# A change to a kernel

A Trainium2 kernel in raw Bass. Each change is traced through the code before it is run; then its result is given, and at the end why.

## The inputs

From the reference program:

~~~python
D_MODEL = 1024
BATCH = 1
SEQ = 256
DEPTH = 1
N_META = 16
CONV_CH = D_MODEL
CONV_WIDTH = 31
RET_HEADS = 4
RET_DK = 256
RET_DV = 512
RET_CHUNK = 128
ROPE_BASE = 10000.0
COLS_CONV = 2 * CONV_CH
COLS_Q = RET_HEADS * RET_DK
COLS_K = RET_HEADS * RET_DK
COLS_V = RET_HEADS * RET_DV
COLS_G = RET_HEADS * RET_DV
COLS_GATE = 2 * D_MODEL
PROJ_COLS = COLS_CONV + COLS_Q + COLS_K + COLS_V + COLS_G + COLS_GATE
N_EXPERTS = 32
TOP_K = 4
D_EXPERT = D_MODEL
SWIGLU_LIMIT = 7.0
SWIGLU_ALPHA = 1.702
EXPERT_BLOCK = 128
EPS = 1e-5
kernel_name = "hybrid_conv_retention_moe_block"
_drawn_inputs = setup_inputs
def setup_inputs(seed: int = 0) -> dict:
    key = jax.random.key(seed)
    ks = jax.random.split(key, 24)
    f32 = jnp.float32
    nrm = lambda k, shape, scale: jax.random.normal(k, shape, f32) * scale
    gain = lambda k, shape: 1.0 + 0.02 * jax.random.normal(k, shape, f32)
    return {
        "x": jax.random.normal(ks[0], (BATCH, SEQ, D_MODEL), f32),
        "meta_tokens": nrm(ks[1], (N_META, D_MODEL), 1.0),
        "norm_mix_w": gain(ks[2], (DEPTH, D_MODEL)),
        "w_in": nrm(ks[3], (DEPTH, D_MODEL, PROJ_COLS), D_MODEL ** -0.5),
        "conv_dw_w": nrm(ks[4], (DEPTH, CONV_WIDTH, CONV_CH), CONV_WIDTH ** -0.5),
        "conv_dw_b": nrm(ks[5], (DEPTH, CONV_CH), 0.02),
        "conv_ln_w": gain(ks[6], (DEPTH, CONV_CH)),
        "conv_ln_b": nrm(ks[7], (DEPTH, CONV_CH), 0.02),
        "w_conv_out": nrm(ks[8], (DEPTH, CONV_CH, D_MODEL), CONV_CH ** -0.5),
        "b_conv_out": nrm(ks[9], (DEPTH, D_MODEL), 0.02),
        "ret_gn_w": gain(ks[10], (DEPTH, RET_HEADS * RET_DV)),
        "w_ret_out": nrm(ks[11], (DEPTH, RET_HEADS * RET_DV, D_MODEL), (RET_HEADS * RET_DV) ** -0.5),
        "w_mix_out": nrm(ks[12], (DEPTH, D_MODEL, D_MODEL), D_MODEL ** -0.5),
        "norm_ffn_w": gain(ks[13], (DEPTH, D_MODEL)),
        "w_router": nrm(ks[14], (DEPTH, D_MODEL, N_EXPERTS), D_MODEL ** -0.5),
        "b_router": nrm(ks[15], (DEPTH, N_EXPERTS), 0.01),
        "w_gate_up": nrm(ks[16], (DEPTH, N_EXPERTS, D_MODEL, 2 * D_EXPERT), D_MODEL ** -0.5),
        "b_gate_up": nrm(ks[17], (DEPTH, N_EXPERTS, 2 * D_EXPERT), 0.02),
        "w_down": nrm(ks[18], (DEPTH, N_EXPERTS, D_EXPERT, D_MODEL), D_EXPERT ** -0.5),
        "b_down": nrm(ks[19], (DEPTH, N_EXPERTS, D_MODEL), 0.02),
        "norm_final_w": gain(ks[20], (D_MODEL,)),
    }
def setup_inputs(seed=0):
    import zlib
    import numpy as np
    out = dict(_drawn_inputs(seed))
    spreads = {}
    factors = {'b_gate_up': 5.497, 'b_down': 6.367, 'norm_final_w': 2.958}
    for name, (base, spread) in spreads.items():
        noise = np.random.default_rng([zlib.crc32(name.encode()), seed]).standard_normal(out[name].shape)
        drawn = base * np.exp(spread * noise) if base else spread * noise
        out[name] = __import__('jax').numpy.asarray(drawn.astype(out[name].dtype))
    for name, factor in factors.items():
        out[name] = (out[name] * factor).astype(out[name].dtype)
    return out
~~~

## The kernel

This version passes the check below. Parts that the changes do not touch are left out, as marked.

~~~python
from contextlib import ExitStack
import concourse.bass as bass
from concourse import mybir
F32 = mybir.dt.float32
I32 = mybir.dt.int32
U32 = mybir.dt.uint32
R32 = mybir.dt.float32r
BF16 = mybir.dt.bfloat16
ALU = mybir.AluOpType
ACT = mybir.ActivationFunctionType
AX_X = mybir.AxisListType.X
P = 128
D = 1024
KC = D // P
META = 16
REAL = 256
TT = REAL // P
TALL = META + REAL
TAPS = 31
PADL = TAPS - 1 - META
HEADS = 4
DK = 256
DV = 512
VC = DV // P
UNIT = 256
HID = 512
NE = 32
TOPK = 4
SLOTS = 64
MAXB = 48
LOADS = 12
AHEAD = 4
PLACES = 16
FIXED = 28
KEPT = 24
HW = KC * UNIT // 2
HS = 4
Y3 = KC * REAL + 256
IN_RET = 8 * TAPS - 9
EPS = 1e-5
LIMIT = 7.0
ALPHA = 1.702
TAP0, LNW, LNB, BCO, GNW, FNW = 0, 256, 264, 272, 280, 296
NPAR = 304
class Chain:
    def __init__(self, eng, sem):
        self.eng, self.sem, self.base, self.n = eng, sem, 0, 0
    def did(self, ins):
        ins.then_inc(self.sem, 1)
        self.n += 1
    def wait(self, back=0):
        self.eng.wait_ge(self.sem, self.base + (self.n - back))
    def enter(self, i, per):
        self.start, self.per = self.base + self.n, per
        self.base, self.n = i * per + self.start, 0
    def leave(self, trips):
        assert self.n == self.per, (self.n, self.per)
        self.base, self.n = self.start + trips * self.per, 0
def build_block(nc, a, out):
    with ExitStack() as ctx:
        def sb(name, shape, dt=F32):
            return ctx.enter_context(nc.sbuf_tensor(name, shape, dt))
        def sem(name):
            return ctx.enter_context(nc.semaphore(name))
        pb = ctx.enter_context(nc.psum_tensor("pb", [P, 8, 512], F32))
# ... lines 66 to 87 left out
        before = sb("before", [P, P])
# ... lines 89 to 110 left out
        def pair_of(rows, n):
            views = [parts[0:rows, pair_at[0] + c * n:pair_at[0] + (c + 1) * n] for c in range(2)]
            pair_at[0] += 2 * n
            return views
# ... lines 115 to 122 left out
        at = [0]
        def tmp(*shape):
            n = 1
            for s in shape:
                n *= s
            v = flat[:, at[0]:at[0] + n]
            at[0] += n
            assert at[0] <= n_scratch
            if len(shape) == 2:
                v = v.rearrange("p (a b) -> p a b", a=shape[0])
            return v
# ... lines 134 to 171 left out
        at[0] = 3072
# ... lines 173 to 223 left out
        min_rdy, clip_rdy, sig_rdy, prod_rdy, act_rdy = (
            sem(n) for n in ("min_rdy", "clip_rdy", "sig_rdy", "prod_rdy", "act_rdy"))
        turned, at_rdy = sem("turned"), sem("at_rdy")
        down_done, y_rdy, scat_done = sem("down_done"), sem("y_rdy"), sem("scat_done")
        ght_done, gslot_rdy, hotT_rdy = sem("ght_done"), sem("gslot_rdy"), sem("hotT_rdy")
        hot_rdy, gathered, xt_rdy = sem("hot_rdy"), sem("gathered"), sem("xt_rdy")
        gh_rdy, sel_rdy, sel_used, slot_step = sem("gh_rdy"), sem("sel_rdy"), sem("sel_used"), sem("slot_step")
        zeroed, b3_step, x3_rdy, xr_rdy = sem("zeroed"), sem("b3_step"), sem("x3_rdy"), sem("xr_rdy")
# ... lines 232 to 235 left out
        def expert_src(e, of, i):
            if isinstance(e, int):
                return of[e, i, :, :]
            return of[bass.ds(e, 1), i, :, :].rearrange("o p n -> p (o n)")
        UC = D // UNIT
        U_A, U_B = 0, UC
        U_Q, U_K, U_V, U_G, U_GA, U_GB = 2 * UC, 3 * UC, 4 * UC, 6 * UC, 8 * UC, 9 * UC
        GATE0 = 2 * UC + 6 * HEADS
        RET0, CONV0 = GATE0 + 2 * UC, GATE0 + 3 * UC
        LRET, LCONV, LMIX = RET0, RET0 + 2 * UC, RET0 + 3 * UC
        def place(u):
            s = (u + 4) % 6
            return s, sum(1 for v in range(u + 1) if (v + 4) % 6 == s)
        def bank_sems(f):
            return (b_full, b_free) if f % 2 else (a_full, a_free)
        def m_raw(u, c):
            s = place(u)[0]
            return ring[:, s, :, :].rearrange("p a b -> p (a b)")[:, c * HW:(c + 1) * HW]
        def place_at(n, count=1):
            if n < 4:
                return split_w[:, n * 2 * D:(n + count) * 2 * D]
            if n < 8:
                return late_w[:, (n - 4) * 2 * D:(n - 4 + count) * 2 * D]
            first = n_scratch - 4 * D + (n - 8) * 2 * D
            return work[:, first:first + count * 2 * D]
        def kept_at(part):
            if part < 2:
                return kept[:, part * 2 * D:(part + 1) * 2 * D]
            return (cv, hw)[part - 2][:, :, :].rearrange("p a b -> p (a b)")
# ... lines 265 to 267 left out
        def _(sp):
            def load(u, src, col):
                s = place(u)[0]
                if u >= 6:
                    before_ = u - 6
                    if before_ < LMIX:
                        sp.wait_ge(m_lo, 2 * before_ + 2)
                sp.dma_start(ring[:, s, :, :].rearrange("p a b -> p (a b)"), src[col, :, :]).then_inc(landed[s], 16)
            def four(i, e):
                b = (i - 1) // 3
                of, q = ((w_dn, 0), (w_gu, 1), (w_gu, 0))[i % 3] if i else (w_gu, 0)
                x = e + (b + 1 if i % 3 == 2 else b) if i else 0
                sp.dma_start(place_at(4 * (i % 4), 4), expert_src(x, of, q)).then_inc(e_in[i % 4], 16)
            def pair_of_four(i, e, half):
                b = (i - 1) // 3
                of, q = ((w_dn, 0), (w_gu, 1), (w_gu, 0))[i % 3]
                x = e + (b + 1 if i % 3 == 2 else b)
                sp.dma_start(place_at(4 * (i % 4) + 2 * half, 2),
                             expert_src(x, of, q)[:, half * 4 * D:(half + 1) * 4 * D]).then_inc(e_in[i % 4], 16)
            def used(i):
                return 4 * i + 4
            def keep(part):
                e = (KEPT - 1) // 3
                sp.dma_start(kept_at(part), expert_src(e, w_dn, 0)[:, part * 2 * D:(part + 1) * 2 * D]).then_inc(kept_in[part], 16)
            def later_pair(n, e, of, i):
                sp.dma_start(place_at(AHEAD + n, 2), expert_src(e, of, i // 4)[:, i % 4 * 2 * D:(i % 4 + 2) * 2 * D]).then_inc(l_in[n // 2], 16)
# ... lines 294 to 298 left out
            def half_unit(c, done):
                sp.dma_start(m_raw(0, c), w_in[U_B, :, c * HW:(c + 1) * HW]).then_inc(done, 16)
# ... lines 301 to 356 left out
            for half in range(2):
                sp.wait_ge(mix_done, 6 + 2 * half)
                pair_of_four(3, 0, half)
            sp.wait_ge(xr_rdy, 2)
            sp.dma_start(nwb, a["norm_final_w"].rearrange("(o n) -> o n", o=1)[0:1, :]
                         .to_broadcast([P, D])).then_inc(nwb_in, 16)
# ... lines 363 to 365 left out
            for i in range(4, 7):
# ... lines 367 to 369 left out
                if i == 4:
                    sp.wait_ge(gathered, 1)
                    sp.wait_ge(xr_rdy, 4)
                    keep(3)
            for i in range(7, unrolled):
# ... lines 375 to 387 left out
            def reload(b, n, e, of, j):
                sp.wait_ge(w_used, LOADS * b + (FIXED * LOADS - 2 * AHEAD + n + 2))
                later_pair(n, e, of, j)
# ... lines 391 to 402 left out
            reload(rounds, 4, el, w_dn, 0)
            sp.wait_ge(w_used, LOADS * rounds + (FIXED * LOADS - 2 * AHEAD + 6 + 2))
            for i in range(2):
                sp.dma_start(place_at(AHEAD + 6 + i), expert_src(el, w_dn, 0)[:, (2 + i) * 2 * D:(3 + i) * 2 * D]).then_inc(end_in[i], 16)
# ... lines 407 to 412 left out
        def _(pool):
# ... lines 414 to 422 left out
            pool.iota(iota_s[:, :], [[1, SLOTS]], base=1, channel_multiplier=0,
                      allow_small_or_imprecise_dtypes=True).then_inc(consts, 1)
            pool.iota(iota_e[:, :], [[1, NE]], base=0, channel_multiplier=0,
                      allow_small_or_imprecise_dtypes=True).then_inc(consts, 1)
            pool.iota(iota_b[:, :], [[1, MAXB]], base=0, channel_multiplier=0,
                      allow_small_or_imprecise_dtypes=True).then_inc(consts, 1)
            pool.memset(upad[:, :, 0:PADL], 0.0).then_inc(consts, 1)
            pool.memset(sg[:, :, :], 0.0).then_inc(consts, 1)
            pool.memset(yn[:, :, :], 0.0).then_inc(yn_done, 1)
            pool.memset(stat[:, 18:20], 0.0).then_inc(rope_done, 1)
            def rsqrt(o, v, n):
                return pool.tensor_tensor(o, v, mhalf[0:v.shape[0], 0:1].to_broadcast([v.shape[0], n]), ALU.pow)
# ... lines 435 to 449 left out
            pool.wait_ge(mix_done, 2 * UC)
            pool.memset(ysb, 0.0).then_inc(y_rdy, 1)
            pool.memset(hotT, 0.0).then_inc(hotT_rdy, 1)
            pool.wait_ge(lgt, TT)
            pool.memset(hg, 0.0).then_inc(min_rdy, 1)
            pool.memset(hu, 0.0).then_inc(clip_rdy, 1)
            for t in range(TT):
                pool.wait_ge(sq_done, 7 + t)
# ... lines 458 to 461 left out
        def _(pe):
            def copyT(o, i, n):
                return pe.transpose(o, i, ident[0:n, 0:n])
            def keep_busy(n, bank):
                for _ in range(n):
                    pe.matmul(pb[:, bank, 0:P], ident[:, :], ident[:, :], start=True, stop=True, skip_group_check=True)
# ... lines 468 to 527 left out
            def turn_y(h1):
                pe.wait_ge(yn_done, 2 * h1 - 1)
                for c in range(VC):
                    for t in range(TT):
                        ins = copyT(pb[:, 4 + 3 * (c // 2), (c % 2) * REAL + t * P:(c % 2) * REAL + (t + 1) * P],
                                    yn[:, t, c * P:(c + 1) * P], P)
                    ins.then_inc(yt_done, 1)
            with pe.Fori(0, HEADS) as h:
# ... lines 536 to 565 left out
                pe.matmul(pb[:, 6, :], sM[ROW2:ROW2 + META, P:REAL], vM[ROW2:ROW2 + META, :], start=True, stop=False)
                pe.matmul(pb[:, 5, :], sA[:, 0:P], vsb[:, 0, :], start=False, stop=True).then_inc(y_done, 1)
                pe.matmul(pb[:, 6, :], sA[:, P:REAL], vsb[:, 0, :], start=False, stop=False)
                pe.wait_ge(s_done, 4 * h + 4)
                pe.matmul(pb[:, 6, :], sB[:, 0:P], vsb[:, 1, :], start=False, stop=True).then_inc(y_done, 1)
            for g in range(UC):
                split_project(2 * GATE0 + 4 * g + 1, 0, g + 17, 0, META, a_free, a_full)
# ... lines 573 to 575 left out
            def all_channels(bank, n, done):
                pe.wait_ge(csum_done, n)
                pe.matmul(pb[:, bank, 0:REAL], ones[:, :], csum, start=True, stop=True).then_inc(done, 1)
            pe.wait_ge(ylo_done, HEADS)
            for r in range(UC):
# ... lines 581 to 583 left out
                for i in range(2):
                    u = LRET + 2 * r + i
                    for c in range(2):
# ... lines 587 to 601 left out
                        if r == 2 and i == 1 and c == 0:
                            pe.wait_ge(lnd_done, 1)
                            pe.matmul(pb[:, 4, 0:REAL], ones[:, :], lnd, start=True, stop=True).then_inc(sum3, 1)
                if r == 0:
                    all_channels(5, 1, sum1)
# ... lines 607 to 627 left out
            def turn_h2(t, half):
                pe.wait_ge(h2_done, 2 * t + half + 1)
                for k in range(4 * half, 4 * half + 4):
                    ins = copyT(pb[:, 4 + 2 * t + half, (k % 4) * P:(k % 4 + 1) * P], hx[:, t, k * P:(k + 1) * P], P)
                ins.then_inc(x2t, 1)
            def router(t, half):
                pe.wait_ge(x2e, 2 * t + half + 1)
                for k in range(4 * half, 4 * half + 4):
                    ins = pe.matmul(pb[:, 4 + 2 * t, 0:NE], xn2T[:, k, t * P:(t + 1) * P], wr[:, k, :],
                                    start=(k == 0), stop=(k == KC - 1))
                if half:
                    ins.then_inc(lgt, 1)
            def gather_first(t, bank, half):
                pe.wait_ge(xf_rdy, t + 1)
                pe.wait_ge(hot_rdy, t + 1)
                for k in range(4 * half, 4 * half + 4):
                    ins = pe.matmul(pb[:, bank, k * SLOTS:(k + 1) * SLOTS], hw[:, t, k * P:(k + 1) * P], hot1[:, t, :],
                                    start=True, stop=True)
                return ins
            pe.wait_ge(a_free, 50)
            for t in range(TT):
                if t:
                    pe.wait_ge(b_free, 50)
                for n in range(UC):
                    s, use = place(LMIX + n)
                    pe.wait_ge(landed[s], 16 * use)
                    for k in range(KC):
                        if t == 0 and n == 0 and k in (0, KC - 2):
                            pe.wait_ge(merged, KC if k else KC - 2)
                        if t and n == 3 and k == KC - 2:
                            pe.wait_ge(route, 1)
                            pe.matmul(pb[:, 0, 0:NE], before[:, :], mask[:, 0, :], start=True, stop=True,
                                      skip_group_check=True).then_inc(rank_done, 1)
                        ins = pe.matmul(pb[:, 2 * t + n // 2, n % 2 * UNIT:(n % 2 + 1) * UNIT], yret[:, k, t * P:(t + 1) * P],
                                        ring[:, s, k, :], start=(k == 0), stop=(k == KC - 1))
# ... lines 663 to 675 left out
            gather_first(0, 5, 1).then_inc(first_done, 1)
            pe.matmul(pb[:, 1, 0:NE], ones[:, :], mask[:, 0, :], start=True, stop=False)
            keep_busy(3, 2)
            pe.wait_ge(route, 2)
            pe.matmul(pb[:, 1, 0:NE], before[:, :], mask[:, 1, :], start=False, stop=True).then_inc(rank_done, 1)
            pe.matmul(pb[:, 0, NE:2 * NE], ones[:, :], mask[:, 0, :], start=True, stop=False, skip_group_check=True)
            pe.matmul(pb[:, 0, NE:2 * NE], ones[:, :], mask[:, 1, :], start=False, stop=True,
                      skip_group_check=True).then_inc(rank_done, 1)
            gather_first(1, 3, 0).then_inc(first_done, 1)
            gather_first(1, 7, 1).then_inc(gathered, 1)
            def gather():
                for k in range(KC):
                    for n in range(3 * TT):
                        ins = pe.matmul(pb[:, 7, k * SLOTS:(k + 1) * SLOTS], x3[:, n % 3, n // 3, k * P:(k + 1) * P],
                                        onehot[:, n // 3, :], start=(n == 0), stop=(n == 3 * TT - 1))
                ins.then_inc(gathered, 1)
            def fixed_unit(g, j):
                def at(n):
                    i, part = 3 * j + 1 + n // 4, n % 4
                    if i == KEPT:
                        pe.wait_ge(kept_in[part], 16)
                        return kept_at(part)
                    count = 1 if i < 3 else 2 if i == 3 else i // 4 + 2
                    if i > KEPT and i % 4 == KEPT % 4:
                        count -= 1
                    pe.wait_ge(e_in[i % 4], 48 * g + 16 * count)
                    return place_at(4 * (i % 4) + part)
                return at
            def later_unit(i):
                def at(n):
                    pe.wait_ge(l_in[n // 2], 16 * i + 16)
                    return place_at(AHEAD + n)
                return at
            def last_unit(i):
                def at(n):
                    if n < 6:
                        return later_unit(i)(n)
                    pe.wait_ge(end_in[n - 6], 16)
                    return place_at(AHEAD + n)
                return at
            def first_unit(n):
                pe.wait_ge(e_in[0], 16)
                return place_at(n)
            def hidden(s, at, n0, sel, n=None, first=False):
                bank = 4 + s
                if n is not None:
                    pe.wait_ge(min_rdy, n)
                    pe.wait_ge(clip_rdy, n)
                for i in range(4):
                    if first and i == 0:
                        pe.wait_ge(xh_rdy, 1)
                    if first and i == 2:
                        pe.wait_ge(xt_rdy, 1)
                    w = at(n0 + i).rearrange("p (k n) -> p k n", k=2)
                    for k in range(2):
                        for u in range(2):
                            ins = pe.matmul(pb[u * SLOTS:(u + 1) * SLOTS, bank, :], xT[:, 2 * i + k, :],
                                            w[:, k, u * HID:(u + 1) * HID], start=(i == 0 and k == 0),
                                            stop=False, skip_group_check=True)
                    if i < 3:
                        ins.then_inc(w_used, 1)
                pe.wait_ge(sel_rdy, sel)
                for u in range(2):
                    ins = pe.matmul(pb[u * SLOTS:(u + 1) * SLOTS, bank, :], pick_e[:, :],
                                    bias3[:, u * D + s * HID:u * D + (s + 1) * HID],
                                    start=False, stop=True, skip_group_check=True)
                ins.then_inc(w_used, 1)
            def turn_act(s, n):
                pe.wait_ge(act_rdy, n)
                for c in range(4):
                    o, i = pb[:, 7, c * SLOTS:(c + 1) * SLOTS], act[:, s, c * P:(c + 1) * P]
                    if c:
                        ins = pe.transpose(o, i, ident[0:SLOTS, 0:SLOTS])
                    else:
                        pe.matmul(o, i, ident[0:SLOTS, 0:SLOTS], start=True, stop=True)
                ins.then_inc(turned, 1)
            def down(s, at, n0, i):
                w = at(n0 + i).rearrange("p (k n) -> p k n", k=2)
                for k in range(2):
                    for c in range(2):
                        ins = pe.matmul(pb[c * SLOTS:(c + 1) * SLOTS, 6, :], actT[:, s, 2 * i + k, :],
                                        w[:, k, c * HID:(c + 1) * HID], start=False,
                                        stop=(s == 1 and i == 1 and k == 1), skip_group_check=True)
                ins.then_inc(w_used, 1)
            def down_bias():
                for c in range(2):
                    ins = pe.matmul(pb[c * SLOTS:(c + 1) * SLOTS, 6, :], pick_e[:, :],
                                    bias3[:, 2 * D + c * HID:2 * D + (c + 1) * HID],
                                    start=True, stop=False, skip_group_check=True)
                ins.then_inc(sel_used, 1)
            def turn_gates():
                for t in range(TT):
                    for c in range(2):
                        ins = pe.matmul(pb[c * SLOTS:(c + 1) * SLOTS, 4, t * P:(t + 1) * P], gatehot[:, t, :], ident[:, :],
                                        start=True, stop=True, skip_group_check=True)
                ins.then_inc(ght_done, 1)
            def add_residual():
                for t in range(TT):
                    for c in range(2):
                        pe.matmul(pb[:, 2 * t + c, :], ident[:, :], hx[:, t, c * 512:(c + 1) * 512],
                                  start=False, stop=False, skip_group_check=True)
            def scatter(start=False, stop=False):
                for t in range(TT):
                    for c in range(2):
                        rows = slice(c * SLOTS, (c + 1) * SLOTS)
                        ins = pe.matmul(pb[:, 2 * t + c, :], hotT[rows, t * P:(t + 1) * P], ysb[rows, :],
                                        start=start, stop=stop, skip_group_check=True)
                    if stop:
                        ins.then_inc(acc_done, 1)
                return ins
            pe.wait_ge(b3_step, 6)
            pe.wait_ge(zeroed, 1)
            hidden(0, first_unit, 0, 1, first=True)
            pe.wait_ge(table_done, 4)
            rounds = pe.value_load(nblocks[0:1, 0:1], min_val=NE - 1 - FIXED, max_val=MAXB - 2 - FIXED)
            last = pe.value_load(nblocks[0:1, 1:2], min_val=NE - 1, max_val=MAXB - 2)
            def first_half(b, at, more, first=False):
                if not more:
                    pe.wait_ge(hotT_rdy, b + 1)
                    pe.wait_ge(y_rdy, b + 1)
                    scatter().then_inc(scat_done, 1)
                hidden(1, at, 0, b + 1, 2 * b + 1)
                if more:
                    pe.wait_ge(hot_rdy, 2 * b + 4)
                    if first:
                        pe.wait_ge(xr_rdy, 4)
                    gather()
                if more:
                    pe.wait_ge(hotT_rdy, b + 1)
                    pe.wait_ge(y_rdy, b + 1)
                    scatter(start=first).then_inc(scat_done, 1)
                pe.wait_ge(min_rdy, 2 * b + 2)
                pe.wait_ge(clip_rdy, 2 * b + 2)
                pe.wait_ge(gh_rdy, 2 * b + 2)
                turn_gates()
                if more:
                    pe.wait_ge(xt_rdy, b + 2)
                turn_act(0, 2 * b + 1)
                down_bias()
            def second_half(b, at, n0):
                pe.wait_ge(at_rdy, 2 * b + 1)
                down(0, at, n0, 0)
                turn_act(1, 2 * b + 2)
                down(0, at, n0, 1)
                pe.wait_ge(at_rdy, 2 * b + 2)
                down(1, at, n0 + 2, 0)
                down(1, at, n0 + 2, 1)
            def whole(b, at, first=False):
                first_half(b, at, True, first)
                pe.wait_ge(gslot_rdy, b + 1)
                hidden(0, at, 4, b + 2, 2 * b + 2)
                second_half(b, at, 8)
            for j in range(8):
                whole(j, fixed_unit(0, j), first=(j == 0))
            with pe.Fori(0, FIXED // 4 - 2) as g:
                for j in range(4):
                    whole(4 * g + (8 + j), fixed_unit(g, 8 + j))
            add_residual()
            with pe.Fori(0, rounds) as i:
                whole(i + FIXED, later_unit(i))
            first_half(last, last_unit(rounds), False)
            second_half(last, last_unit(rounds), 4)
            pe.wait_ge(hotT_rdy, last + 2)
            pe.wait_ge(y_rdy, last + 2)
            scatter(stop=True)
        @block.scalar
        def _(sc):
            sc.wait_ge(consts, 4)
            sc.activation(stat[:, 20:21], mhalf[:, :], ACT.Square)
            for t in range(3):
                rows_ = META if t == 2 else P
                if t == 2:
                    sc.wait_ge(meta_in, 16)
                else:
                    sc.wait_ge(x_in[t], 16)
                if t:
                    sc.wait_ge(sq_done, t)
                sc.activation(junk1[0:rows_, :], hm[0:META, :] if t == 2 else hx[:, t, :], ACT.Square,
                              accum_out=stat[0:rows_, t:t + 1]).then_inc(sq_done, 1)
            def bias_part(rows):
                sc.activation(bias3[rows, :], brows[rows, :], ACT.Copy).then_inc(b3_step, 1)
            def high(u, c):
                s, use = place(u)
                if u == 0:
                    sc.wait_ge(landed[s] if c else begun, 16)
                elif c == 0:
                    sc.wait_ge(landed[s], 16 * use)
                if u >= 2:
                    if c == 0:
                        sc.wait_ge(m_used, u - 1)
                    elif u < RET0 + 2:
                        sc.wait_ge(bank_sems(u)[0], 2 * (u // 2))
                    elif u < LCONV + 2 and u % 2 == 0:
                        sc.wait_ge(r_used, (u - RET0) // 2)
# ... lines 870 to 873 left out
            def tokens_high(t):
                if t < 2:
                    src = pb[:, 4 + 2 * t:6 + 2 * t, :].rearrange("p b (k n) -> p (b k) n", n=P)
                    dst = nhi[:, :, META + t * P:META + (t + 1) * P]
                else:
                    src = pb[:, 2, 0:KC * META].rearrange("p (k n) -> p k n", n=META)
                    dst = nhi[:, :, 0:META]
                sc.activation(dst, src, ACT.Copy).then_inc(colse, 1)
# ... lines 882 to 901 left out
            def y_high(h):
                sc.wait_ge(rt_done, 4 * (h + 2))
                sc.activation(yhi[h], rT[:, (h + 1) * VC:(h + 2) * VC, :], ACT.Copy).then_inc(yhi_done, 1)
# ... lines 905 to 983 left out
            def evacuate(t, half):
                sc.wait_ge(x2t, 2 * t + half + 1)
                sc.activation(xn2T[:, 4 * half:4 * half + 4, t * P:(t + 1) * P],
                              pb[:, 4 + 2 * t + half, :].rearrange("p (k n) -> p k n", n=P), ACT.Copy).then_inc(x2e, 1)
            def square_half(half):
                sc.wait_ge(h2_done, 3 + half)
                sc.wait_ge(sq_done, 4 + half)
                sc.activation(junk2[:, 512:1024], hx[:, 1, half * 512:(half + 1) * 512], ACT.Square,
                              accum_out=stat[:, 2 - half:3 - half]).then_inc(sq_done, 1)
            def normalize(t):
                sc.wait_ge(pow_done, 4 + t)
                sc.wait_ge(h2_done, 2 * t + 2)
                sc.activation(hw[:, t, :], hx[:, t, :], ACT.Copy, scale=stat[:, 6 + t:7 + t]).then_inc(xf_rdy, 1)
            def first_part(t):
                sc.wait_ge(xf_rdy, t + 1)
                sc.activation(x3[:, 0, t, :], hw[:, t, :], ACT.Copy).then_inc(x3_rdy, 1)
            def second_part(t, of):
                sc.wait_ge(xr_rdy, 2 * t + 1)
                sc.activation(x3[:, 1, t, :], of, ACT.Copy).then_inc(x3_rdy, 1)
            evacuate(0, 0)
# ... lines 1004 to 1011 left out
            normalize(1)
            first_part(1)
            for t in range(TT):
                sc.wait_ge(shift_done, t + 1)
                sc.activation(gate4[:, t, :], gate4[:, t, :], ACT.Exp, accum_out=stat[:, 10 + t:11 + t]).then_inc(exp_done, 1)
            second_part(1, hw[:, 1, :])
            sc.wait_ge(table_done, 4)
            last = sc.value_load(nblocks[0:1, 1:2], min_val=NE - 1, max_val=MAXB - 2)
            def sigmoid(n):
                sc.wait_ge(min_rdy, n + 1)
                sc.activation(sig, hg, ACT.Sigmoid, scale=ALPHA).then_inc(sig_rdy, 1)
            def act_turned(s, n):
                sc.wait_ge(turned, n)
                sc.activation(actT[:, s, :, :], pb[:, 7, 0:4 * SLOTS].rearrange("p (c n) -> p c n", n=SLOTS),
                              ACT.Copy).then_inc(at_rdy, 1)
            def slot_gates(b):
                sc.wait_ge(ght_done, b + 1)
                sc.wait_ge(hotT_rdy, b + 1)
                sc.activation(gates, pb[:, 4, 0:REAL], ACT.Copy, accum_out=gslot).then_inc(gslot_rdy, 1)
            def weigh(b, used):
                sc.wait_ge(w_used, used)
                sc.wait_ge(scat_done, b + 1)
                sc.wait_ge(gslot_rdy, b + 1)
                sc.activation(ysb, pb[:, 6, :], ACT.Copy, scale=gslot).then_inc(y_rdy, 1)
            sigmoid(1)
            with sc.Fori(0, last) as b:
                sc.activation(stat[:, 20:21], mhalf[:, :], ACT.Sigmoid)
                sigmoid(2 * b + 2)
                slot_gates(b)
                act_turned(0, 2 * b + 1)
                act_turned(1, 2 * b + 2)
                sigmoid(2 * b + 3)
                weigh(b, LOADS * b + 16)
            sigmoid(2 * last + 2)
            slot_gates(last)
            act_turned(0, 2 * last + 1)
            act_turned(1, 2 * last + 2)
            weigh(last, LOADS * last + 12)
            for t in range(TT):
                sc.wait_ge(acc_done, t + 1)
                if t:
                    sc.wait_ge(sq_done, 6 + t)
                sc.activation(junk2, pb[:, 2 * t:2 * t + 2, :].rearrange("p a b -> p (a b)"), ACT.Square,
                              accum_out=stat[:, t:t + 1]).then_inc(sq_done, 1)
            sc.wait_ge(weighed, 1)
            sc.wait_ge(pow_done, 6)
            sc.activation(osb[:, 0, :], hw[:, 0, :], ACT.Copy, scale=stat[:, 6:7]).then_inc(out_rdy[0], 1)
        @block.vector
        def _(dve):
            def variance(t, rows, n):
                dve.wait_ge(sq_done, n)
                dve.tensor_scalar(stat[0:rows, 3 + t:4 + t], stat[0:rows, t:t + 1], 1.0 / D, EPS, ALU.mult,
                                  ALU.add).then_inc(vr_done, 1)
            dve.memset(bias3[3 * NE:P, :], 0.0).then_inc(zeroed, 1)
            for c in (22, 23):
                dve.memset(stat[:, c:c + 1], 0.0).then_inc(a_free, 1)
            dve.wait_ge(wmb_done, 1)
            for t in range(3):
                rows = META if t == 2 else P
                dve.wait_ge(pow_done, t + 1)
                dve.scalar_tensor_tensor(out=xn[0:rows, t, :], in0=wmb[0:rows, :], scalar=stat[0:rows, 6 + t:7 + t],
                                         in1=hm[0:META, :] if t == 2 else hx[:, t, :], op0=ALU.mult, op1=ALU.mult).then_inc(xn_done, 1)
            def low(u, c):
                dve.wait_ge(m_hi, 2 * u + c + 1)
                dve.tensor_tensor(wlo[:, 2 * (u % 2) + c, :], m_raw(u, c), whi[:, 2 * (u % 2) + c, :].bitcast(F32),
                                  ALU.subtract).then_inc(m_lo, 1)
            low(0, 0)
            for t in range(3):
                dve.wait_ge(colse, t + 1)
                if t < 2:
# ... lines 1082 to 1094 left out
            def gated_input(i):
                for j in range(2):
                    dve.wait_ge(b_full, 2 * i + (1 + j))
                    dve.wait_ge(a_free, 2 * i + (3 + j))
                    dve.tensor_tensor(upad[:, 2 * i + j, PADL:PADL + TALL], pb[:, 2 + j, 0:TALL],
                                      sigb[:, j, :], ALU.mult).then_inc(b_free, 1)
            def convolve(first, last):
                for q in range(first, last):
                    i, w, j = q // (2 * TAPS), q % (2 * TAPS) // 2, q % 2
                    u, acc = upad[:, 2 * i + j, w:w + REAL], cacc[:, j, :]
# ... lines 1105 to 1128 left out
            def gate_y(h):
                h1 = h + 2
                dve.wait_ge(a_free, 6 * h1 + 4)
                dve.wait_ge(b_free, 6 * h1 + 4)
                for c in range(VC):
                    dve.wait_ge(yt_done, 4 * h1 - (2 if c < 2 else 0))
                    w = par[:, GNW + h * VC + c:GNW + h * VC + c + 1]
                    dve.scalar_tensor_tensor(out=rT[:, (h + 1) * VC + c, :],
                                             in0=pb[:, 4 + 3 * (c // 2), (c % 2) * REAL:(c % 2 + 1) * REAL], scalar=w,
                                             in1=sg[:, c, :], op0=ALU.mult, op1=ALU.mult).then_inc(rt_done, 1)
            def decayed(h):
                dve.wait_ge(sc_done, 3 * h + 2)
                dve.tensor_tensor(sA, pb[:, 7, 0:REAL], decay[:, h, 0:REAL], ALU.mult).then_inc(s_done, 1)
                for r, n in ((0, 0), (ROW2, P)):
                    dve.tensor_tensor(sM[r:r + META, n:n + P], pb[0:META, 7, REAL + n:REAL + n + P],
                                      decay[0:META, h, META + n:META + n + P], ALU.mult).then_inc(s_done, 1)
            def decayed_late(h):
                dve.wait_ge(sc_done, 3 * h + 3)
                dve.tensor_tensor(sB, pb[:, 4, 0:P], decay[:, h, 0:P], ALU.mult).then_inc(s_done, 1)
# ... lines 1148 to 1162 left out
            def group_norm(h):
                dve.wait_ge(gp_done, h + 1)
                for t in range(TT):
                    dve.tensor_scalar(yn[:, t, :], pb[:, 5 + t, :], bmv[:, t, 0:1], stat[:, 18 + t:19 + t],
                                      ALU.subtract, ALU.mult).then_inc(yn_done, 1)
# ... lines 1168 to 1184 left out
            def y_low(h):
                dve.wait_ge(yhi_done, h + 1)
                part = slice((h + 1) * VC, (h + 2) * VC)
                dve.tensor_tensor(ylo[:, part, :], rT[:, part, :], yhi[h].bitcast(F32), ALU.subtract).then_inc(ylo_done, 1)
# ... lines 1189 to 1241 left out
            def gated_ret(r):
                f = RET0 + r
                full, free = bank_sems(f)
                dve.wait_ge(b_free, 2 * GATE0 // 2 + 2 * r + 4)
                for j in range(2):
                    dve.wait_ge(full, 2 * (f // 2) + 1 + j)
                    dve.tensor_tensor(yret[:, 2 * r + j, :], pb[:, 2 * (f % 2) + j, 0:REAL], sgb[:, 2 * r + j, :],
                                      ALU.mult).then_inc(free, 1)
            def ret_lows(r):
                for u in (LRET + 2 * r + 2, LRET + 2 * r + 3):
                    low(u, 0)
                    low(u, 1)
            def add_channels(src, tmp, n):
                dve.tensor_tensor(tmp[:, 0:4, :], src[:, 0:4, :], src[:, 4:8, :], ALU.add).then_inc(csum_step, 1)
                dve.wait_ge(csum_step, 2 * n - 1)
                dve.tensor_tensor(tmp[:, 4:6, :], tmp[:, 0:2, :], tmp[:, 2:4, :], ALU.add).then_inc(csum_step, 1)
                dve.wait_ge(csum_step, 2 * n)
                dve.tensor_tensor(csum, tmp[:, 4, :], tmp[:, 5, :], ALU.add).then_inc(csum_done, 1)
# ... lines 1260 to 1324 left out
            def residual(t, half):
                part = slice(half * 512, (half + 1) * 512)
                dve.wait_ge(mix_done, 4 * t + 2 * half + 2)
                dve.tensor_tensor(hx[:, t, part], hx[:, t, part], pb[:, 2 * t + half, :], ALU.add).then_inc(h2_done, 1)
            def weigh_router():
                col = par[:, FNW:FNW + KC].rearrange("p (k o) -> p k o", o=1).to_broadcast([P, KC, NE])
                dve.tensor_tensor(wr, wr, col, ALU.mult).then_inc(wr_rdy, 1)
            rt = Chain(dve, route_step)
            def do(ins):
                rt.did(ins)
                rt.wait()
# ... lines 1336 to 1350 left out
            def settle(t):
                dve.wait_ge(rank_done, t + 1)
                do(dve.scalar_tensor_tensor(out=slot[:, t, :], in0=pb[:, t, 0:NE], scalar=1.0, in1=mask[:, t, :],
                                            op0=ALU.add, op1=ALU.mult))
                dve.tensor_scalar(hot1[:, t, :], iota_s[:, :], slot[:, t, 0:1], None, ALU.is_equal).then_inc(hot_rdy, 1)
            def rest_of(t, to, parts):
                dve.wait_ge(x3_rdy, parts)
                dve.tensor_tensor(to, hw[:, t, :], x3[:, 0, t, :], ALU.subtract).then_inc(xr_rdy, 1)
            def third_part(t, of, parts):
                dve.wait_ge(x3_rdy, parts)
                dve.wait_ge(xr_rdy, 2 * t + 1)
                dve.tensor_tensor(x3[:, 2, t, :], of, x3[:, 1, t, :], ALU.subtract).then_inc(xr_rdy, 1)
            def shift(t):
                dve.tensor_scalar(gate4[:, t, :], top[:, t, 0:TOPK], top[:, t, 0:1], None,
                                  ALU.subtract).then_inc(shift_done, 1)
# ... lines 1366 to 1411 left out
            def pick_rows(b):
                col = tabf[:, b:b + 1] if isinstance(b, int) else tabf[:, bass.ds(b, 1)]
                dve.tensor_scalar(pick_e[:, :], eid[:, :], col, None, ALU.is_equal).then_inc(sel_rdy, 1)
            def fnw(k0, k1):
                return par[:, FNW + k0:FNW + k1].rearrange("p (k o) -> p k o", o=1).to_broadcast([P, k1 - k0, SLOTS])
            def tokens(n):
                dve.wait_ge(gathered, n)
                dve.tensor_tensor(xT, pb[:, 7, :].rearrange("p (k n) -> p k n", n=SLOTS), fnw(0, KC), ALU.mult).then_inc(xt_rdy, 1)
            dve.wait_ge(eid_in, 16)
            pick_rows(0)
# ... lines 1422 to 1424 left out
            for half in range(2):
# ... lines 1426 to 1432 left out
                dve.wait_ge(half_done, 3 + half)
                dve.tensor_tensor(part, part, fnw(4 * half, 4 * half + 4), ALU.mult).then_inc(xt_rdy if half else xh_rdy, 1)
            rest_of(1, hw[:, 1, :], 3)
            further_blocks()
# ... lines 1437 to 1444 left out
            dve.wait_ge(table_done, 4)
            last = dve.value_load(nblocks[0:1, 1:2], min_val=NE - 1, max_val=MAXB - 2)
            def gate_rows(n, e):
                first = isinstance(e, int)
                for t in range(TT):
                    dve.tensor_scalar(gatehot[:, t, :], iota_s[:, :], slot[:, t, e:e + 1] if first else slotc[:, t:t + 1],
                                      gdense[:, t, e:e + 1] if first else gdense[:, t, bass.ds(e, 1)],
                                      ALU.is_equal, ALU.mult).then_inc(gh_rdy, 1)
                dve.wait_ge(gh_rdy, 2 * n + 2)
            def next_rows(n, e):
                if isinstance(e, int):
                    here, ahead = slot[:, :, e:e + 1], off[:, n:n + 1]
                else:
                    here, ahead = slot[:, :, bass.ds(e, 1)], off[:, bass.ds(n, 1)]
                dve.tensor_scalar(slotc[:, :].rearrange("p (t o) -> p t o", o=1), here, ahead, None,
                                  ALU.subtract).then_inc(slot_step, 1)
                dve.wait_ge(slot_step, n)
                for t in range(TT):
                    dve.tensor_scalar(onehot[:, t, :], iota_s[:, :], slotc[:, t:t + 1], None,
                                      ALU.is_equal).then_inc(hot_rdy, 1)
            def activate(s, n, used):
                dve.wait_ge(w_used, used)
                if not isinstance(n, int):
                    dve.wait_ge(act_rdy, n - 1)
                elif n == 1:
                    dve.wait_ge(min_rdy, 1)
                    dve.wait_ge(clip_rdy, 1)
                dve.tensor_scalar(hg, pb[0:SLOTS, 4 + s, :], LIMIT, None, ALU.min).then_inc(min_rdy, 1)
                dve.tensor_scalar(hu, pb[SLOTS:P, 4 + s, :], -LIMIT, LIMIT, ALU.max, ALU.min).then_inc(clip_rdy, 1)
                dve.wait_ge(sig_rdy, n)
                dve.tensor_tensor(sig, sig, hg, ALU.mult).then_inc(prod_rdy, 1)
                dve.wait_ge(clip_rdy, n + 1)
                dve.wait_ge(prod_rdy, n)
                dve.scalar_tensor_tensor(out=act[:, s, :], in0=hu, scalar=1.0, in1=sig, op0=ALU.add,
                                         op1=ALU.mult).then_inc(act_rdy, 1)
            def slots_hot(b):
                dve.wait_ge(gslot_rdy, b + 1)
                dve.tensor_scalar(hotT, gates, 0.0, None, ALU.is_gt).then_inc(hotT_rdy, 1)
            gate_rows(0, 0)
            next_rows(1, 1)
            activate(0, 1, 4)
            with dve.Fori(0, last) as b:
                e1 = dve.value_load(table[0:1, bass.ds(b + 2, 1)], min_val=0, max_val=NE - 1)
                e2 = dve.value_load(table[0:1, bass.ds(b + 3, 1)], min_val=0, max_val=NE - 1)
                activate(1, 2 * b + 2, LOADS * b + 8)
                tokens(b + 2)
                dve.wait_ge(sel_used, b + 1)
                pick_rows(b + 1)
                slots_hot(b)
                gate_rows(b + 1, e1)
                next_rows(b + 2, e2)
                activate(0, 2 * b + 3, LOADS * b + 12)
            activate(1, 2 * last + 2, LOADS * last + 8)
            slots_hot(last)
            def weigh_output(t):
                dve.wait_ge(sq_done, 7 + t)
                dve.tensor_tensor(hw[:, t, :], pb[:, 2 * t:2 * t + 2, :].rearrange("p a b -> p (a b)"), nwb,
                                  ALU.mult).then_inc(weighed, 1)
            dve.wait_ge(nwb_in, 16)
            weigh_output(0)
            weigh_output(1)
            dve.wait_ge(weighed, 2)
            dve.wait_ge(pow_done, 7)
            dve.tensor_scalar(osb[:, 1, :], hw[:, 1, :], stat[:, 7:8], None, ALU.mult).then_inc(out_rdy[1], 1)
NAMES = ["x", "meta_tokens", "norm_mix_w", "w_in", "conv_dw_w", "conv_dw_b", "conv_ln_w", "conv_ln_b", "w_conv_out",
         "b_conv_out", "ret_gn_w", "w_ret_out", "w_mix_out", "norm_ffn_w", "w_router", "b_router", "w_gate_up",
         "b_gate_up", "w_down", "b_down", "norm_final_w"]
def shape_tables():
    import numpy as np
    f = np.float32
    inv = (f(10000.0) ** (-np.arange(0, DK, 2, dtype=f) / f(DK))).astype(f)
    ang = (inv[:, None] * np.arange(TALL, dtype=f)[None, :]).astype(f)
    lg = np.log1p(-np.exp2(-5.0 - np.arange(HEADS)))
    n = np.arange(TALL)[None, :] - np.arange(P)[:, None]
    dec = np.where(n[:, None, :] >= 0, np.exp(lg[None, :, None] * np.maximum(n, 0)[:, None, :]), 0.0) * DK ** -0.5
    rows = np.arange(P)
    eid = np.where(rows < 3 * NE, rows % NE, -1).astype(f)[:, None].repeat(SLOTS, 1)
    return {"eid": np.ascontiguousarray(eid), "cos": np.cos(ang).astype(f), "sin": np.sin(ang).astype(f), "decay": np.ascontiguousarray(dec.astype(f))}
def expert_units(w_gate_up, w_down):
    gu = w_gate_up[0].reshape(NE, 8, P, 2, 2, HID).transpose(0, 4, 2, 1, 3, 5).reshape(NE, 2, P, 8 * D)
    dn = w_down[0].reshape(NE, 8, P, D).transpose(0, 2, 1, 3).reshape(NE, 1, P, 8 * D)
    return {"w_gate_up": gu, "w_down": dn}
def mixer_units(w):
    n = w.shape[2] // UNIT
    return w[0].reshape(-1, KC, P, n, UNIT).transpose(0, 3, 2, 1, 4).reshape(-1, P, KC * UNIT)
def kernel(**inputs):
    import numpy as np
    import concourse.bacc as bacc
    from concourse.bass_utils import run_bass_kernel_spmd as run
    nc = bacc.Bacc("TRN2", target_bir_lowering=False, num_devices=1, dynamic_dma_scratch_size=1024)
    arrays, aps = {}, {}
    tables = shape_tables()
# ... lines 1537 to 1539 left out
    for name in dict.fromkeys(NAMES + list(tables)):
        arr = np.ascontiguousarray(tables[name] if name in tables else inputs[name])
        arrays[f"in_{name}"] = arr
        aps[name] = nc.dram_tensor(f"in_{name}", arr.shape, mybir.dt.from_np(arr.dtype), kind="ExternalInput").ap()
    out = nc.dram_tensor("out_0", (1, REAL, D), F32, kind="ExternalOutput").ap()
# ... lines 1545 to 1547 left out
~~~

## The check

Each version is built for the chip and then run in the instruction-level simulator with its race detector on. The run must end, and the outputs must be finite and agree with the reference within bounds. A version can fail by a data race, a semaphore race, a deadlock, NaN or inf, wrong values, a read of memory that it has not written, or a refusal by the build. The simulator fills memory that was never written with NaN and refuses most reads of bytes that still belong to an earlier tile.

## Change 1, to the kernel above

~~~diff
--- before.py
+++ after.py
@@ -789,29 +789,33 @@
             pe.wait_ge(table_done, 4)
             rounds = pe.value_load(nblocks[0:1, 0:1], min_val=NE - 1 - FIXED, max_val=MAXB - 2 - FIXED)
             last = pe.value_load(nblocks[0:1, 1:2], min_val=NE - 1, max_val=MAXB - 2)
-            def first_half(b, at, more, first=False):
-                if not more:
-                    pe.wait_ge(hotT_rdy, b + 1)
-                    pe.wait_ge(y_rdy, b + 1)
-                    scatter().then_inc(scat_done, 1)
+            def first_half(b, at, first=False):
                 hidden(1, at, 0, b + 1, 2 * b + 1)
-                if more:
-                    pe.wait_ge(hot_rdy, 2 * b + 4)
-                    if first:
-                        pe.wait_ge(xr_rdy, 4)
-                    gather()
-                if more:
-                    pe.wait_ge(hotT_rdy, b + 1)
-                    pe.wait_ge(y_rdy, b + 1)
-                    scatter(start=first).then_inc(scat_done, 1)
+                pe.wait_ge(hot_rdy, 2 * b + 4)
+                if first:
+                    pe.wait_ge(xr_rdy, 4)
+                gather()
+                pe.wait_ge(hotT_rdy, b + 1)
+                pe.wait_ge(y_rdy, b + 1)
+                scatter(start=first).then_inc(scat_done, 1)
                 pe.wait_ge(min_rdy, 2 * b + 2)
                 pe.wait_ge(clip_rdy, 2 * b + 2)
                 pe.wait_ge(gh_rdy, 2 * b + 2)
                 turn_gates()
-                if more:
-                    pe.wait_ge(xt_rdy, b + 2)
+                pe.wait_ge(xt_rdy, b + 2)
                 turn_act(0, 2 * b + 1)
                 down_bias()
+            def last_half(b, at):
+                pe.wait_ge(hotT_rdy, b + 1)
+                pe.wait_ge(y_rdy, b + 1)
+                scatter().then_inc(scat_done, 1)
+                pe.wait_ge(min_rdy, 2 * b + 2)
+                pe.wait_ge(clip_rdy, 2 * b + 2)
+                pe.wait_ge(gh_rdy, 2 * b + 2)
+                turn_gates()
+                turn_act(0, 2 * b + 1)
+                down_bias()
+                hidden(1, at, 0, b + 1, 2 * b + 1)
             def second_half(b, at, n0):
                 pe.wait_ge(at_rdy, 2 * b + 1)
                 down(0, at, n0, 0)
@@ -821,7 +825,7 @@
                 down(1, at, n0 + 2, 0)
                 down(1, at, n0 + 2, 1)
             def whole(b, at, first=False):
-                first_half(b, at, True, first)
+                first_half(b, at, first)
                 pe.wait_ge(gslot_rdy, b + 1)
                 hidden(0, at, 4, b + 2, 2 * b + 2)
                 second_half(b, at, 8)
@@ -833,7 +837,7 @@
             add_residual()
             with pe.Fori(0, rounds) as i:
                 whole(i + FIXED, later_unit(i))
-            first_half(last, last_unit(rounds), False)
+            last_half(last, last_unit(rounds))
             second_half(last, last_unit(rounds), 4)
             pe.wait_ge(hotT_rdy, last + 2)
             pe.wait_ge(y_rdy, last + 2)
@@ -1042,9 +1046,9 @@
                 act_turned(1, 2 * b + 2)
                 sigmoid(2 * b + 3)
                 weigh(b, LOADS * b + 16)
-            sigmoid(2 * last + 2)
             slot_gates(last)
             act_turned(0, 2 * last + 1)
+            sigmoid(2 * last + 2)
             act_turned(1, 2 * last + 2)
             weigh(last, LOADS * last + 12)
             for t in range(TT):
@@ -1494,8 +1498,8 @@
                 gate_rows(b + 1, e1)
                 next_rows(b + 2, e2)
                 activate(0, 2 * b + 3, LOADS * b + 12)
+            slots_hot(last)
             activate(1, 2 * last + 2, LOADS * last + 8)
-            slots_hot(last)
             def weigh_output(t):
                 dve.wait_ge(sq_done, 7 + t)
                 dve.tensor_tensor(hw[:, t, :], pb[:, 2 * t:2 * t + 2, :].rearrange("p a b -> p (a b)"), nwb,
~~~

### Trace

1. Hunks in order.
   - PE `first_half` loses `more`; the sequence for whole blocks keeps hidden(1), gather, scatter, gate turn, `turn_act(0)`, `down_bias`.
   - New `last_half`: scatter (banks 0-3), waits on `min_rdy`, `clip_rdy`, `gh_rdy`, `turn_gates` (bank 4), `turn_act(0)` (bank 7), `down_bias` (bank 6, `pick_e`, `sel_used`), then `hidden(1)` (bank 5, `w_used`).
   - `whole` and the final call use the new signatures.
   - Scalar tail: `sigmoid(2 * last + 2)` moves behind `slot_gates(last)` and `act_turned(0, ...)`.
   - Vector tail: `slots_hot(last)` moves ahead of `activate(1, ...)`.

2. Whole blocks. With `more` true the old text ran hidden(1), hot_rdy wait, optional xr_rdy wait, gather, hotT_rdy and y_rdy waits, scatter, three waits, turn_gates, xt_rdy wait, turn_act, down_bias. The new body has the same lines in that order. For b = 0, `first` still reaches `scatter(start=first)`. Nothing changes there.

3. Do the waits before `turn_gates` still get satisfied now that hidden(1) of the last block is later? `min_rdy` begins at 1 from the pool memset, and `activate(s, n, ...)` raises it to n+1. Vector trip b = last-1 ends with n = 2*last+1, giving 2*last+2. `clip_rdy` has the same count. For last = 31 the PE waits for 64, and trip 30 supplies 64 from n = 63. `gh_rdy` is 2 after `gate_rows(0, 0)` and gains 2 per trip: 2*last+2 after trip last-1, or 64. None of these needs hidden(1) of the last block.

4. Bank 4. Its previous reader is `activate(0, 2*last+1)`, the two tensor_scalar reads that increment min_rdy and clip_rdy to 2*last+2. Both are waited for before turn_gates. The writes use start=True in separate partition halves. The four matmuls write disjoint columns in each half and nothing accumulates, so clearing bits does no harm. The scalar reader waits `ght_done` at last+1, which comes from the final matmul; the Trainium skill's tensor engine page states that matmuls complete in program order.

5. Bank 7. `turn_act(0, 2*last+1)` waits act_rdy 2*last+1, produced by activate n = 2*last+1 in the last loop trip. Could an older reader of bank 7 be active? The last gather was for this block, and its reader `tokens(last+1)` was waited through xt_rdy = last+1 in whole(last-1). Then act_turned(0) and act_turned(1) of that block were awaited by `at_rdy` 2*last in `second_half(last-1)`. No gather occurs in the last block, so no further reader exists.

6. Bank 6. `down_bias` now runs before hidden(1). The earlier reader is `weigh(last-1)`, which raises y_rdy to last+1 (memset 1 plus last weighs). `last_half` opens with `pe.wait_ge(y_rdy, b + 1)`. This closes the overwrite. The later `down` matmuls use start=False on the same two halves, and hidden(1) between them writes bank 5, so the bias and has_written bits of bank 6 survive.

7. Is `pick_e` correct for down_bias, which formerly followed hidden(1)'s `sel_rdy` wait for last+1? In whole(last-1), `hidden(0, at, 4, b + 2, ...)` already waited sel_rdy = last+1 on PE. The vector's `pick_rows(b + 1)` in trip last-1 is that write, and no trip follows to overwrite it. `bias3` readiness was waited with b3_step 6 and zeroed. The suspicion closes on that hidden(0) wait.

8. Bank 5. hidden(1) has n = 2*last+1, so it waits min_rdy and clip_rdy at 2*last+1, reached by activate(1, 2*last), the previous reader. xT was awaited in whole(last-1) by xt_rdy last+1, before hidden(0). Its group uses start at i = 0, k = 0 on each half and stops at the bias.

9. w_used count. First hidden: 4; each whole adds 4+4+4 = 12. Entering the last block it is 12*last+4. hidden(1) makes 12*last+8, matching `activate(1, ..., LOADS * last + 8)`. Four downs follow, but `weigh` waits 12*last+12, matching. down_bias touches sel_used only, so its move shifts no w_used value. The visible final load waits are 12*rounds+336 with last = rounds+28, that is 12*last, already passed. `last_unit` still reads places 4-7, then 8-11, under unchanged waits.

10. Deadlock walk at the tail, last = 31. Scalar ends its loop at weigh(30), then slot_gates(31) needs ght_done 32 and hotT_rdy 32. hotT_rdy is 1 + 31 = 32. PE reaches turn_gates after y_rdy 32, which scalar has given. Vector meanwhile sits in slots_hot(31) waiting gslot_rdy 32; PE does not need vector for turn_gates, turn_act(0) (act_rdy 63 already issued), down_bias or hidden(1). gslot_rdy arrives, hotT is written, and activate(1, 64) gets w_used 380 from hidden(1).

11. Does moving the sigmoid form a cycle? Scalar needs `turned` 63 for act_turned(0), which PE issues before hidden(1). at_rdy becomes 63. Then sigmoid(64) waits min_rdy 65 from activate(1, 64), which in turn waits sig_rdy 64 only after that increment. PE waits at_rdy 63, does one down, and waits act_rdy 64 for turn_act(1); vector produces it from sig. Scalar then takes turned 64. The chain is acyclic. sig_rdy counts stay in the same sequence: 1 + 2*31 + 1 = 64.

12. Shared buffers on vector. slots_hot(last) overwrites `hotT` that scatter(last) reads: gslot_rdy last+1 follows ght_done last+1, which follows that scatter on PE. `gates` is read after slot_gates wrote it. Its previous content was read by slots_hot(last-1), closed by hotT_rdy last+1. The allocations are left out; in the loop hotT already stays live through activate(0), while gates precedes or overlaps activate(1), so no reuse follows from the printed lines.

13. Same-engine scalar hazard: weigh(last-1) reads `gslot` as scale, and slot_gates(last) writes it as accum_out with no sigmoid between now. ght_done last+1 is reached only after PE saw y_rdy last+1, the completion of weigh(last-1). That write-after-read is ordered.

14. `sig` and `hg`. sigmoid(64) overwrites sig after min_rdy 65; activate(1, 64) first waits act_rdy 63, so the old sig and hg reads ended. `hu` falls under the same wait. act[:, 1] was last read by turn_act(1, 62), before w_used 380. actT[:, 0] was read by block 30's downs, all before `turned` 63 on PE.

15. End. weigh(last) has gslot from slot_gates(last), scat_done last+1 and w_used 12*last+12. Its ysb write follows scatter(last). The final scatter waits hotT_rdy and y_rdy last+2, both delivered, and stop=True raises acc_done. Operands, engines and register expressions are ones the old code already used, so no new build constraint appears.

16. Weighing: no fault was found. The riskiest new access is down_bias writing bank 6 and reading pick_e ahead of hidden(1), closed by `pe.wait_ge(y_rdy, b + 1)` and by hidden(0)'s earlier `pe.wait_ge(sel_rdy, sel)` at last+1. The forecast is a pass with the same arithmetic as before.

Verdict before the run: it passes the check (chance of passing: 95 in 100).

### Result

The version passed the check.

## Why change 1 passed

A near version failed with a data race:

~~~text
PsumBankConflict: PSUM bank conflict (core 0): PE WRITE(pb) and the earlier DVE READ(pb) both use PSUM bank 4, partitions 64-95, and nothing orders them: the earlier instruction is DVE instruction #1096 and engine PE is only synchronized with DVE instructions through #1095.
Prior Instruction I-6592 : DVE TensorScalarPtr out=[dt.float32@work_set+768:[[23584, 64], [1, 512]]] in=[dt.float32@pb_set+264192:[[4096, 64], [1, 512]], -7, 7] op0=AluOpType.max reverse0=False op1=AluOpType.min reverse1=False apply_transpose=False is_tensor_scalar_addr=False is_scalar_tensor_tensor=False is_tensor_tensor_scan=False negate_second_output=False  update:S[clip_rdy]++1
[cut]
~~~

From that version to this one:

~~~diff
--- before.py
+++ after.py
@@ -810,6 +810,6 @@
                 pe.wait_ge(y_rdy, b + 1)
                 scatter().then_inc(scat_done, 1)
-                pe.wait_ge(min_rdy, 2 * b + 1)
-                pe.wait_ge(clip_rdy, 2 * b + 1)
+                pe.wait_ge(min_rdy, 2 * b + 2)
+                pe.wait_ge(clip_rdy, 2 * b + 2)
                 pe.wait_ge(gh_rdy, 2 * b + 2)
                 turn_gates()
~~~

The easiest place to break is bank 4. `turn_gates()` overwrites it with the gates just after `activate(0, 2*last+1)` reads it twice, first for `hg` (partitions 0-63), then for `hu` (64-127).

For last = 31 the clip read is the 63rd. With one Pool memset before it, `clip_rdy` then stands at 64. `pe.wait_ge(clip_rdy, 2 * b + 2)` asks for 64; the near version asked for 63, which the previous clip already gives.

The message names exactly this read: max -7, min 7, `update:S[clip_rdy]++1`, against a PE write at partitions 64-95. `gh_rdy` does not help, since `gate_rows` precedes `activate(0, ...)`, and the `act_rdy` wait stands in `turn_act`, after `turn_gates()`.

The minimum read was likely already ordered: the scalar engine's `sigmoid(2 * b + 3)` waits for it before `weigh` raises `y_rdy`, which PE awaits. That fits "synchronized ... through #1095", so the clip wait is the decisive one. The kernel before the change had the same 2b+2 waits ahead of `turn_gates()`.

The rule, from the message and the Trainium skill's PSUM page, is that two engines must be ordered on one bank and quadrant. The chip was not run.

The trace in hindsight. The forecast was right. Step 4 decided it, with the counts of step 3: both bank 4 reads raise `min_rdy` and `clip_rdy` to 2*last+2, and PE waits for both.

Step 9 is inexact: "The visible final load waits are 12*rounds+336" holds for the two loads into `end_in`; `reload(rounds, 4, el, w_dn, 0)` waits for 12*rounds + 336 - 8 + 4 + 2 = 12*rounds + 334. Both lie below 12*last+4, so nothing follows.

Step 12 rests partly on left-out allocations for `gates` and `hotT`. The pass settles that doubt for the simulator only. Step 16 ranks bank 6 as the riskiest access, while the near version fell at bank 4.

To carry over. When a PE overwrite of a PSUM bank is moved ahead of other work, count each reader's semaphore separately: one read may be ordered through another engine while its neighbour in the same bank rests on a single wait value.
